# A change to a kernel

A Trainium2 kernel in raw Bass. Each change is traced through the code before it is run; then its result is given, and at the end why.

## The inputs

From the reference program:

~~~python
D_MODEL = 1024
BATCH = 1
SEQ = 256
DEPTH = 2
DA_HEADS = 4
DA_HEAD_DIM = 64
DA_WIDTH = DA_HEADS * 2 * DA_HEAD_DIM
CONV_CH = 512
CONV_WIDTH = 31
SB_HEADS = 8
SB_HEAD_DIM = 64
SB_WIDTH = SB_HEADS * SB_HEAD_DIM
N_BRANCH = 3
Q_BLOCK = 128
ROPE_THETA = 10000.0
MAX_POS_OFFSET = 1024
EPS = 1e-6
NEG_INF = -1e30
IN_SIZES = (DA_WIDTH, DA_WIDTH, DA_WIDTH, 2 * CONV_CH, SB_WIDTH, SB_WIDTH, SB_WIDTH, N_BRANCH * D_MODEL)
IN_COLS = sum(IN_SIZES)
IN_SPLITS = tuple(int(v) for v in np.cumsum(IN_SIZES)[:-1])
N_EXPERTS = 64
TOP_K = 8
N_GROUPS = 8
TOPK_GROUPS = 4
EXPERT_FF = 256
SHARED_FF = 256
ROUTED_SCALE = 2.5
EXPERT_BLOCK = 128
CTX_LEN = 256
GRID_W = 64
N_EVEN = (DEPTH + 1) // 2
N_ODD = DEPTH // 2
M_HEADS = 4
M_HEAD_DIM = D_MODEL // M_HEADS
M_WIDTH = M_HEADS * M_HEAD_DIM
M_CHUNK = 128
M_CONV = 3
P_WINDOWS = (2, 4, 8, 16)
P_GROUPS = len(P_WINDOWS)
P_GROUP_DIM = D_MODEL // P_GROUPS
P_WIDTH = P_GROUPS * P_GROUP_DIM
AB_WIDTH = M_WIDTH + P_WIDTH
def setup_inputs(seed=0):
    out = dict(first_inputs(seed))
    for name, value in second_inputs(seed + 1).items():
        if name != "x":
            out[name + "_2"] = value
    return out
def setup_inputs(seed=0):
    import zlib
    import numpy as np
    out = dict(_drawn_inputs(seed))
    spreads = {}
    factors = {'norm_mix_g': 4.078,
     'qn_g': 5.141,
     'kn_g': 6.735,
     'lam_q1': 4.167,
     'lam_k1': 6.063,
     'subln_g': 4.576,
     'b_dw': 5.315,
     'conv_ln_g': 6.273,
     'conv_ln_b': 8.0,
     'b_proj_b': 5.381,
     'g_pre_2': 3.778,
     'g_post_2': 7.163,
     'ab_mnorm_2': 22.421,
     'ab_pool_scale_2': 8.0,
     'c_sink_2': 64.0,
     'lam_q2': 2.858}
    for name, (base, spread) in spreads.items():
        noise = np.random.default_rng([zlib.crc32(name.encode()), seed]).standard_normal(out[name].shape)
        drawn = base * np.exp(spread * noise) if base else spread * noise
        out[name] = __import__('jax').numpy.asarray(drawn.astype(out[name].dtype))
    for name, factor in factors.items():
        out[name] = (out[name] * factor).astype(out[name].dtype)
    return out
~~~

## The kernel

This version passes the check below. Parts that the changes do not touch are left out, as marked.

~~~python
import math
from contextlib import ExitStack
import numpy as np
import concourse.bass as bass
from concourse import mybir
F32 = mybir.dt.float32
I32 = mybir.dt.int32
U32 = mybir.dt.uint32
ALU = mybir.AluOpType
ACT = mybir.ActivationFunctionType
AX = mybir.AxisListType.X
P = 128
D = 1024
NEG = -1.0e30
# ... lines 15 to 20 stand in the diff
MORE = 36
FIXED = 6
ALONE = 2
# ... lines 24 to 41 left out
def passes():
    out, at = [], {1: FIXED, 2: FIXED + ALONE, 4: NARROW}
    for p, n in enumerate(ORDER):
        first = 2 * p
        if first >= FIXED:
            first = at[n]
# ... lines 48 to 55 left out
def make_consts():
    p = np.arange(P)
    cols = []
    at = [0]
# ... lines 60 to 84 left out
    before = np.where(p[:, None] < p[None, :], 0.0, NEG)
# ... lines 86 to 122 left out
        self.sem, self.name, self.table, self.ps, self.n = sem, name, table, ps, 0
# ... lines 124 to 131 left out
    def also(self, *key):
        assert key not in self.table, key
        self.table[key] = (self.sem, self.n)
    def all(self):
        return self.sem, self.n
class Kit:
    def __init__(self, nc, ctx, I, consts, out):
        self.nc, self.ctx, self.I, self.consts, self.out = nc, ctx, I, consts, out
        self.te, self.ac, self.ve, self.gp, self.sp = nc.tensor, nc.scalar, nc.vector, nc.gpsimd, nc.sync
        self.ev, self.ps = {}, {}
        self.pe = Signal(self.sem("matmul_done"), "pe", self.ev, self.ps)
        self.act = Signal(self.sem("act_done"), "act", self.ev, self.ps)
        self.dve = Signal(self.sem("dve_done"), "dve", self.ev, self.ps)
        self.pool = Signal(self.sem("pool_done"), "pool", self.ev, self.ps)
# ... lines 146 to 156 left out
        self.items, self.flat = [], {}
# ... lines 158 to 161 left out
    def bank(self, *until, only=None):
        if only is None:
            only = self.rot[self.turn % len(self.rot)]
            self.turn += 1
        for key in self.until[only]:
            sem, value = yield key
            if self.te_seen.get(sem.name, 0) < value:
                self.te.wait_ge(sem, value)
                self.te_seen[sem.name] = value
        self.until[only] = until
        return self.banks[only]
    def plan(self, key, units, parts, place=None):
# ... lines 174 to 178 left out
        if self.over or (self.need is not None and self.need not in K.ev):
# ... lines 180 to 186 left out
def run(K, programs, lasting=()):
# ... lines 188 to 195 left out
def step(stream):
    got = None
    while True:
        try:
            key = stream.send(got)
        except StopIteration:
            return False
        if key == PAUSE:
            return True
        got = yield key
def pause(n):
    for _ in range(n):
        yield PAUSE
def meet(K, eng, own, name, wait=True):
# ... lines 210 to 212 left out
            sem, value = yield ("end", name, other)
            if value > 0 and not (other == "pe" and own.name == "pe"):
                eng.wait_ge(sem, value)
def products(te, o, pairs, first=True, last=True, lax=False):
    for i, (l, r) in enumerate(pairs):
        ins = te.matmul(o, l, r, start=(first and i == 0), stop=(last and i == len(pairs) - 1), skip_group_check=lax)
    return ins
class Arena:
    def __init__(self, K, at=0):
        self.K, self.at = K, at
# ... lines 223 to 232 left out
def memory(K):
    nc, ctx = K.nc, K.ctx
    late = CONST_COLS["band"][0]
    K.cst = K.sb("cst", [P, late + 2048])
    K.cst_place = K.cst[:, late:late + 2048]
    K.ring_t = K.sb("ring", [P, UNITS * UNIT])
    K.x_halves = K.sb("xT", [P, 2, 8, 256])
    K.xT = K.x_halves[:, 1]
    K.hT = K.sb("hT", [P, 4096])
    K.par = K.sb("par", [P, 938])
    K.by_rank = [K.sb("by_rank", [P, EXPERTS])[:, :].bitcast(I32)] * LAYERS
    K.ar = K.sb("ar", [P, AR_COLS])
    K.banks = [ctx.enter_context(nc.psum_tensor(f"ps{i}", [P, 512], F32)) for i in range(8)]
    K.wdw = [K.sb(f"wdw{l}", [P, 124]) for l in range(LAYERS)]
    K.pmisc = K.sb("pmisc", [P, P])
    K.cosT, K.sinT = K.sb("cosT", [P, 256]), K.sb("sinT", [P, 256])
    K.landed = [K.sem(f"ring_landed{i}") for i in range(2 * UNITS)]
    K.mod_kept = [nc.dram_tensor(f"mod_kept{i}", (8, D), F32).ap() for i in range(4)]
    K.s_more = [[K.sem(f"more_landed{l}{i}") for i in range(2)] for l in range(LAYERS)]
    K.more = [[Signal(K.sem(f"more_{n}{l}"), n, K.ev, K.ps) for n in ("pe", "act", "dve")] for l in range(LAYERS)]
    K.h = K.hT[:, 0:2048].rearrange("p (k t) -> p k t", k=8)
    K.merged = K.hT[:, 2048:4096].rearrange("p (k t) -> p k t", k=8)
    K.ident, K.ones = C(K, "ident"), C(K, "ones")
    at = [0]
# ... lines 257 to 261 left out
    K.craw = col(24).rearrange("p (c k) -> p c k", c=3)
    K.cact = col(24).rearrange("p (c k) -> p c k", c=3)
    K.bmod = [col(48).rearrange("p (j k) -> p j k", j=6) for _ in range(LAYERS)]
    K.bmod2 = [col(24).rearrange("p (j k) -> p j k", j=3) for _ in range(2)]
    K.gmix, K.gffn, K.gpre, K.gpost = [[col(8) for _ in range(2)] for _ in range(4)]
    K.brow = [col(64) for _ in range(LAYERS)]
    K.bgate, K.sink = col(4), col(16)
    K.mods = [col(48).rearrange("p (c j k) -> p c j k", c=1, j=6) for _ in range(LAYERS)]
    K.mods2 = [col(48).rearrange("p (c j k) -> p c j k", c=2, j=3) for _ in range(2)]
    K.neglam, K.sublnS = [[col(1) for _ in range(LAYERS)] for _ in range(2)]
    K.lams, K.lexp = col(4), col(4)
    K.amix, K.affn = [[col(8) for _ in range(LAYERS)] for _ in range(2)]
    K.sc2, K.gt2 = [[col(16).rearrange("p (s k) -> p s k", s=2) for _ in range(2)] for _ in range(2)]
    K.e_x, K.t_x = [[col(MORE)] * LAYERS for _ in range(2)]
    K.e_int = [col(1).bitcast(I32) for _ in range(LAYERS)]
    K.n_int = [col(1).bitcast(I32) for _ in range(LAYERS)]
    K.ctx_st = col(4)
# ... lines 279 to 281 left out
def k_major(flat, n, k=8):
    return flat[:, 0:k * n].rearrange("p (k n) -> p k n", k=k)
def places(l):
# ... lines 285 to 287 left out
    for p, of in enumerate(PASS):
# ... lines 289 to 294 left out
        for name, free in (("up", up), ("down", down)):
            for r, _ in of:
                place = min(free, key=lambda k: free[k][0])
# ... lines 298 to 303 left out
def ring_plan(K):
    I = K.I
    def cols(key, w, c0, n, units):
# ... lines 307 to 325 left out
    def experts(l):
        where = K.where[l]
        wide = [("proj_ps", l, 2, 7), ("mod", *later_parts(l)[-1])]
        first = {"wide": wide, "x": [("merged", l, 0, 7)], "h": [("h_turned", l, 1, 1)],
                 "consts": [("used", "down", 0, K.where[0]["consts"][1])] if l else []}
        for p, of in enumerate(PASS):
# ... lines 332 to 334 left out
            for name in ("up", "down"):
                for r, _ in of:
                    (kind, u), before = where[name, r]
                    if name == "up":
                        parts = [(lambda f: f[:, 0:UNIT], ("w1", 8)), (lambda f: f[:, UNIT:2 * UNIT], ("w3", 8))]
                    else:
                        parts = [(lambda f: f[:, 0:UNIT], ("w2", 2))]
                    if kind in ("slot", "half", "last"):
                        place = kind, u
                    else:
                        place = views(name, kind, u), [("used", before[0], l, before[1])] if before else first[kind]
# ... lines 346 to 351 left out
    for l in range(LAYERS):
# ... lines 353 to 360 left out
        for key in later_parts(l)[:BESIDE]:
            mod(*key)
        for b, n in enumerate(("w_proj_a", "w_proj_b", "w_proj_c")):
# ... lines 364 to 368 left out
        for q in range(2):
            half(("out", l, q), I["w_out"][l], q)
# ... lines 371 to 376 stand in the diff
    for g in range(4):
        cols(("pin", g), abw, 5 * D + g * 256, 256, 1)
        cols(("pgate", g), abw, 6 * D + g * 256, 256, 1)
# ... lines 380 to 385 stand in the diff
    for j in range(4):
        cols(("cq", j), cw, j * 256, 256, 1)
    cols(("ckv",), cw, D, 512, 2)
    cols(("cz",), cw, D + 512, D, 4)
    rows(("cout",), I["c_w_out_2"][0], 8, 4)
    pos, live, base = 0, [], None
    K.loads = []
    def ring(key, pos, units, parts):
        nonlocal live
        under = [x for x in live if x[0] < pos + units and pos < x[1]]
        live = [x for x in live if x not in under] + [(pos, pos + units, key)]
# ... lines 397 to 405 stand in the diff
        elif place[0] == "slot":
            base = (pos + 1) // 2 if base is None else base
            pos = ring(key, 2 * ((base + place[1]) % 5), units, parts)
        elif place[0] == "half":
            ring(key, 2 * ((base + 4) % 5) + place[1], units, parts)
        else:
            ring(key, UNITS - 1, units, parts)
# ... lines 413 to 415 left out
def sp_program(K):
# ... lines 417 to 422 left out
    for n, (key, under, parts) in enumerate(K.loads):
# ... lines 424 to 426 left out
        for event in under:
            sp.wait_ge(*(yield event))
        k = n % len(landed)
        for dst, src in parts:
            if key[0] in ("up", "down") and key[2] < EXPERTS:
                src = expert_weights(K, key[1], expert.get(key[1:], key[2]), *src)
            sp.dma_start(dst, src).then_inc(landed[k], 16)
# ... lines 434 to 441 left out
    arena = Arena(K, 10360)
    K.rows, K.lamrow, K.posi = arena(3, P), arena(8, 64), arena(256)
    K.posf, K.ang, K.rn, K.wrap = [arena(256) for _ in range(4)]
    K.rt0 = arena(2, 1024)
    K.xin = K.hT[:, 0:2048].rearrange("p (i d) -> p i d", i=2)
    I = K.I
    K.misc, at = [], 0
    K.misc_rows = []
# ... lines 450 to 467 left out
    K.n_rows = at
    K.PM = {k: K.pmisc[:, o:o + n] for k, o, n in K.misc}
def act_params(K):
    ac, I = K.ac, K.I
# ... lines 472 to 475 left out
def pool_params(K):
    I = K.I
    K.gp.wait_ge(*(yield ("ring", "mod", 0, 1, 1)))
    def load(dst, src, slow=False):
        K.gp.dma_start(dst, src, allow_slow_non_contiguous=slow).then_inc(K.s_par, 16)
# ... lines 481 to 484 left out
    for dst, src in K.misc_rows:
# ... lines 486 to 497 left out
        for dst, n in ((K.gpre, "g_pre_2"), (K.gpost, "g_post_2")):
# ... lines 499 to 504 left out
def late_consts(K):
    late = CONST_COLS["band"][0]
    K.gp.wait_ge(*(yield ("used", *K.where[1]["consts"][:1], 1, K.where[1]["consts"][1])))
    K.gp.dma_start(K.cst[:, late:K.consts.shape[1]], K.consts[:, late:]).then_inc(K.s_late, 16)
def pe_mod_rows(K, name, l, j, col, only=None):
    te = K.te
# ... lines 511 to 524 left out
    te, rows = K.te, pe_mod_rows(K, "mod", 0, j, first_cond(K))
# ... lines 526 to 541 left out
    for key in early_parts(l)[n:n + 1]:
# ... lines 543 to 550 left out
def act_mod_row(K, l, n):
    parts = early_parts(l) + later_parts(l)
    for q in range(2):
        K.ac.wait_ge(*(yield ("mod_ps", *parts[n], q)))
# ... lines 555 to 559 left out
def pe_mod_later(K, l, n0, n1, bank=None):
    for name, q, j in later_parts(l)[n0:n1]:
        col = first_cond(K) if name == "mod" else (lambda kk: K.cact2[:, kk, :])
        yield from pe_mod_rows(K, name, q, j, col, only=bank)
def act_mod_later(K, l, n0, n1):
    first = len(early_parts(l))
    for n in range(n0, min(n1, len(later_parts(l)))):
        yield from act_mod_row(K, l, first + n)
def pool_mods(K, l, n0, n1):
    gp, parts = K.gp, early_parts(l) + later_parts(l)
    for n in range(n0, min(n1, len(parts))):
        key = parts[n]
# ... lines 572 to 583 left out
    ve = K.ve
# ... lines 585 to 611 left out
def act_mod_first(K, j):
    for q in range(2):
        K.ac.wait_ge(*(yield ("mod_ps", "mod", 0, j, q)))
        dst = K.rt0[:, j, :].rearrange("p (k f) -> p f k", k=8)[:, q * 64:(q + 1) * 64, :]
# ... lines 616 to 618 left out
    te = K.te
# ... lines 620 to 627 left out
    ac = K.ac
# ... lines 629 to 636 left out
def dve_mod_first(K, j):
    part = K.mods[0][:, 0, j, :]
# ... lines 639 to 648 left out
    te = K.te
# ... lines 650 to 658 left out
    ac = K.ac
# ... lines 660 to 668 left out
    ve, own = K.ve, K.dve.all
# ... lines 670 to 712 left out
def act_norm_sum(K, tag, c0, n, sq, r, before, table=True):
    ac = K.ac
# ... lines 715 to 718 left out
        for key in before(k):
# ... lines 720 to 724 left out
    ac.activation(r, r, ACT.Exp, scale=-0.5).then_inc(*K.act("rstd", tag))
# ... lines 726 to 732 left out
def act_norm(K, tag, c0, n, h, shift, sq, r, before, table=True):
# ... lines 734 to 740 left out
        ins = K.te.matmul(b[:, 0:n], K.ones, sq[:, k, :], start=(k == 0), stop=(k == 7))
    ins.then_inc(*K.pe("norm_sum", tag, ps=b))
def dve_norm(K, tag, c0, n, h, scale, r):
    ve = K.ve
# ... lines 745 to 753 left out
def layer_memory(K):
    arena = Arena(K)
    K.sq8, K.r1 = arena(8, 256), arena(256)
    arena = Arena(K)
    K.qR, K.kR = arena(4, 256), arena(4, 256)
    K.va, K.vc = arena(2, 512), arena(2, 512)
    K.hpad, K.acc = arena(4, 286), arena(4, 256)
    K.qc, K.kc = K.merged[:, 0:4, :], K.merged[:, 4:8, :]
    keep = arena.at
    K.q_raw, K.q_sq, K.q_t1, K.q_r = [[arena(2, 256) for _ in range(2)] for _ in range(4)]
    arena = Arena(K, keep)
    K.oa, K.oc = arena(4, 256), arena(4, 256)
    K.diff = [dict(s=arena(2, 256), a=arena(256), st=arena(8), at=arena(3, P), o=arena(256)) for _ in range(2)]
# ... lines 767 to 770 left out
    room = arena(256)
# ... lines 772 to 920 left out
def dve_projections(K, l):
# ... lines 922 to 942 left out
    for it in range(4):
        turned, pr = (K.qR, K.kR)[it // 2], it % 2
        r, t1, raw = K.q_r[it % 2], K.q_t1[it % 2], K.q_raw[it % 2]
# ... lines 946 to 1322 left out
def moe_memory(K):
# ... lines 1324 to 1353 left out
    room = K.more_pick.rearrange("p b a n -> p (b a n)")
# ... lines 1355 to 1766 left out
def choose(K, dve, lists, x0, s):
    ve, iota = K.ve, C(K, "iota")[:, 0:SLOTS]
    one, at = K.more_one, K.more_at
    pick = K.more_pick.rearrange("p b a (i e) -> p b a i e", i=2)
    posm, mk, e_x, t_x = lists
    for b in range(2):
# ... lines 1773 to 1775 left out
        for a, src in enumerate((posm, mk)):
# ... lines 1777 to 1780 left out
            dst = at[:, b, :] if a == 0 else K.more_tok_w[:, b, :, 1]
# ... lines 1782 to 1787 left out
def dve_listing(K, l):
    ve, own = K.ve, K.dve.all
    nb, t1, se, nrow, over = K.nb, K.t1, K.se, K.nrow[0:MORE, :], K.over[0:MORE, :]
    row = C(K, "row")[0:MORE, :]
    found, first, none, t2 = [K.listed[0:MORE, n, 0:1] for n in range(2)] + [K.listed[0:MORE, n, 1:2] for n in range(2)]
# ... lines 1793 to 1906 left out
def sp_load_more(K, l, x):
# ... lines 1908 to 1910 left out
    for dst, n, k in ((a[:, 0, :], "w1", 8), (a[:, 1, :], "w3", 8), (b, "w2", 2)):
        src = K.I[n][l][bass.ds(e, 1), :, :].rearrange("a (p k) f -> p (a k f)", k=k)
        sp.dma_start(dst, src).then_inc(K.s_more[l][x % 2], 16)
# ... lines 1914 to 1974 left out
def act_beyond(K, l, x):
# ... lines 1976 to 1978 left out
    ac.activation(K.x_b[:, 0:4, :], g0[:, :].rearrange("p (k s) -> p k s", k=4), ACT.Copy).then_inc(*act("b_x", l, x, 0))
    ac.wait_ge(*(yield ("b_up", l, x)))
    ac.activation(K.u_b, g1[:, 0:256], ACT.Silu).then_inc(*act("b_silu", l, x))
    ac.wait_ge(*(yield ("b_down", l, x, 0)))
    ac.activation(K.o_b[:, 0:512], o0[:, :], ACT.Copy).then_inc(*act("b_o", l, x, 0))
# ... lines 1984 to 2000 left out
def act_sum(K, l):
    for i in range(2):
        for q in range(2):
            K.ac.activation(K.y_s[:, i, q * 512:(q + 1) * 512], K.banks[2 * i + q][:, :],
                            ACT.Copy).then_inc(*K.act("y", l, i, q))
# ... lines 2006 to 2016 left out
def dve_sum(K, l):
    for k in range(8):
        K.ve.wait_ge(*(yield ("y_turned", l, k)))
# ... lines 2020 to 2025 stand in the diff
    spare = K.ym.rearrange("p k t -> p (k t)")
    K.g16 = spare[:, 0:512]
    K.gates = spare[:, 512:2560].rearrange("p (j t) -> p j t", j=4)
    K.scan = spare[:, 2560:3584].rearrange("p (j t) -> p j t", j=2)
    K.aR = spare[:, 3584:4096]
    after_y = arena.at
    K.nM = [arena(512) for _ in range(2)]
    K.acol, K.ecol = arena(4, 2, 4), arena(4, 2, 4)
    keep = arena.at
    K.pad = [arena(2, 272) for _ in range(2)]
    K.lev = [arena(2, 272) for _ in range(2)]
    K.dif = [arena(2, 512) for _ in range(2)]
    K.pool_gate = [arena(512) for _ in range(2)]
    arena = Arena(K, keep)
    K.vaug = arena(4, 257)
# ... lines 2041 to 2047 stand in the diff
    rows, more = [arena(512) for _ in range(4)], K.cst[:, recip:recip + 768]
    K.Cd = [[(rows[0], 0), (rows[1], 0), (more[:, 0:256], 256), (more[:, 512:640], 384)],
# ... lines 2050 to 2052 left out
    K.ab_gain, _, K.h_tok = arena(2, 1024), arena(512), [arena(1024) for _ in range(2)]
    K.ab_add, K.ab_sq = arena(1024), arena(1024)
    K.ab_st = arena(4, 8)
    flat = K.x_halves.rearrange("p s k t -> p (s k t)")
    K.x_tok, K.ctx_tok = [flat[:, n:n + 2048].rearrange("p (i d) -> p i d", i=2) for n in (0, 2048)]
# ... lines 2058 to 2060 left out
    K.at1 = [arena(256) for _ in range(2)]
    K.head = [dict(s=arena(2, 512), p=arena(2, 4, P), st=arena(8, 2)) for _ in range(2)]
    K.neg_sink = arena(16)
# ... lines 2064 to 2069 stand in the diff
    for q in range(2):
        dve_scale(K, K.sc2[l][:, q, :], K.mods2[l][:, q, 1, :], K.gpre[l])
        K.ve.tensor_tensor(K.gt2[l][:, q, :], K.mods2[l][:, q, 2, :], K.gpost[l], ALU.mult).then_inc(*K.dve())
    K.dve.also("scales2", l)
    K.ve.wait_ge(*K.dve.all())
def pe_scan(K):
    te, h = K.te, K.h2
    w = K.flat["gates",][:, 0:128].rearrange("p (k n) -> p k n", k=8)
    b = yield from K.bank(("g16",))
    te.wait_ge(*(yield ("ring", "gates")))
    products(te, b[0:16, :], [(w[:, kk, :], h[:, kk, :]) for kk in range(8)]).then_inc(*K.pe("g16_ps", ps=b))
# ... lines 2081 to 2098 left out
def act_scan(K):
# ... lines 2100 to 2102 left out
    ac.activation(K.g16[0:16, :], K.ps["g16_ps",][0:16, :], ACT.Copy).then_inc(*K.act("g16"))
# ... lines 2104 to 2109 left out
    for d in range(2):
# ... lines 2111 to 2122 left out
        ac.activation(K.acol[:, :, d, :], ps[:, 0:16].rearrange("p (j h) -> p j h", j=4),
                      ACT.Copy).then_inc(*K.act("acol", d))
# ... lines 2125 to 2127 left out
def dve_scans(K, d, dst, src, op, init):
    ve = K.ve
    if d == 0:
        ve.tensor_tensor_scan(dst, src, src, init, op, ALU.bypass).then_inc(*K.dve())
        return
    for s in range(2):
# ... lines 2134 to 2136 left out
        ve.tensor_tensor_scan(o, a, a, init if s == 0 else dst[:, 0:1], op, ALU.bypass).then_inc(*K.dve())
def dve_scan(K):
# ... lines 2139 to 2141 left out
    for d in range(2):
# ... lines 2143 to 2145 left out
        ve.scalar_tensor_tensor(lf, lf, 0.0, e, ALU.min, ALU.subtract).then_inc(*K.dve())
# ... lines 2147 to 2151 left out
        ve.tensor_tensor(K.aR[0:4, :], li, B, ALU.subtract).then_inc(*K.dve())
# ... lines 2153 to 2155 left out
        ve.wait_ge(*own())
        ve.tensor_scalar(nM, nM, -1.0, None, ALU.mult).then_inc(*K.dve())
        ve.wait_ge(*own())
# ... lines 2159 to 2164 stand in the diff
    for name, tag in (("pin", "pool_in"), ("pgate", "pool_gate")):
        w = k_major(K.flat[name, 0], 256)
        te.wait_ge(*(yield ("ring", name, 0)))
        te.wait_ge(*(yield ("ctx_h", 7)))
        for c in range(2):
            b = begun[name, c] = yield from K.bank((tag, 0, c))
            products(te, b[:, 0:256], [(w[:, kk, c * P:(c + 1) * P], K.hc[:, kk, :]) for kk in range(8)])
        if name == "pin":
            yield from pe_norm(K, ("second", 0), 256, K.sq8)
# ... lines 2174 to 2217 stand in the diff
def act_pools(K):
    ac = K.ac
    yield from act_norm(K, ("second", 0), 256, 256, K.h2[:, :, 256:512], [K.mods2[0][:, 1, 0, :]], K.sq8, K.r1,
# ... lines 2221 to 2242 stand in the diff
def dve_pools(K):
    ve, own = K.ve, K.dve.all
    ve.wait_ge(K.s_late, 16)
# ... lines 2246 to 2254 stand in the diff
                ve.wait_ge(*own())
                if lv == 0:
# ... lines 2257 to 2269 left out
                ve.wait_ge(*(yield ("mixed_ps", g - 2, 1)))
            ve.tensor_tensor(segments(K.dif[g % 2][:, c, :]), o[:, :, 8:264], p[:, :, 8:264],
# ... lines 2272 to 2277 stand in the diff
            ve.scalar_tensor_tensor(K.yp[:, 2 * g + c, :], K.ps["mixed_ps", g, c][:, :],
                                    K.PM["pscale"][:, 2 * g + c:2 * g + c + 1],
                                    K.pool_gate[c], ALU.mult, ALU.mult).then_inc(*K.dve("yp", g, c))
            yield from step(scan)
    while (yield from step(scan)):
        pass
def pool_pools(K):
    K.gp.wait_ge(*(yield ("y_turned", 1, 7)))
    K.gp.wait_ge(*(yield ("ctx_h", 7)))
    K.gp.tensor_copy(K.h2[:, :, 0:256], K.hc).then_inc(*K.pool("ctx_kept"))
    K.gp.wait_ge(*(yield ("h", ("second", 0), 7, 0)))
# ... lines 2289 to 2294 stand in the diff
        lo, hi = i * P, (i + 1) * P
        if d == 0:
# ... lines 2297 to 2309 left out
            out.append(r)
    return out
# ... lines 2312 to 2326 stand in the diff
    te.wait_ge(*(yield ("ring", "o", hd)))
    for j in range(4):
        if j % 2 == 0:
            b = yield from K.bank(("o_gate", hd, j // 2), only=4 + j // 2)
        products(te, b[:, (j % 2) * 256:(j % 2) * 256 + 256],
                 [(h[:, kk, j * P:(j + 1) * P], w[:, kk, :]) for kk in range(8)]).then_inc(*K.pe("o_ps", hd, j, ps=b))
        yield PAUSE
    K.pe.also("used", "o", hd)
    w = k_major(K.flat["z", hd], 256)
    te.wait_ge(*(yield ("ring", "z", hd)))
    for c in range(2):
        b = yield from K.bank(("z_gate", hd, c), only=6 + c)
        for half in range(2):
            cols = slice(half * 256, half * 256 + 256)
# ... lines 2341 to 2359 left out
def act_tokens(K):
    K.ac.wait_ge(*(yield ("x_back", 1, 4)))
    for i in range(2):
        for k0 in (0, 4):
            dst = K.x_tok[:, i, :].rearrange("p (d k) -> p k d", k=8)[:, k0:k0 + 4, :]
            K.ac.activation(dst, K.ps["x_back", i, k0][:, :].rearrange("p (k t) -> p k t", k=4),
                            ACT.Copy).then_inc(*K.act("x_tok", i, k0))
def pe_heads(K):
    te, h = K.te, K.h2
    yield from meet(K, te, K.pe, "pools")
# ... lines 2370 to 2381 stand in the diff
            b = yield from K.bank(("v", hd, j))
            products(te, b[:, 0:256], [(h[:, kk, j * P:(j + 1) * P], w[:, kk, :])
                                       for kk in range(8)]).then_inc(*K.pe("v_ps", hd, j, ps=b))
        K.pe.also("used", "v", hd)
# ... lines 2386 to 2391 left out
        for i in range(4):
            t0 = 0 if i < 2 else 256
            b = yield from K.bank(("scores", hd, 0, i), ("scores", hd, 1, i))
            if i == 0:
                te.wait_ge(*(yield ("k_conv_done", hd)))
# ... lines 2397 to 2416 left out
        while (yield from step(outer)):
# ... lines 2418 to 2421 left out
def act_heads(K):
    ac = K.ac
    yield from meet(K, ac, K.act, "pools")
# ... lines 2425 to 2440 stand in the diff
                ac.wait_ge(*(yield ("v_ones",)))
            ac.activation(K.vaug[:, j, 0:256], K.ps["v_ps", hd, j][:, 0:256], ACT.Copy).then_inc(*K.act("v", hd, j))
# ... lines 2443 to 2464 left out
        for q in range(2):
            ac.wait_ge(*(yield ("z_ps", hd, 2 * q + 1)))
            ac.activation(K.zT[:, q, :], K.ps["z_ps", hd, 2 * q][:, :], ACT.Silu).then_inc(*K.act("z_gate", hd, q))
# ... lines 2468 to 2473 left out
def dve_finish(K, hd):
    for c in range(2):
        K.ve.wait_ge(*(yield ("hs_turned", hd, c)))
        K.ve.wait_ge(*(yield ("z_gate", hd, c)))
        K.ve.scalar_tensor_tensor(K.ym[:, 2 * hd + c, :], K.ps["hs_turned", hd, c][:, :],
                                  K.PM["mnorm"][:, 2 * hd + c:2 * hd + c + 1], K.zT[:, c, :], ALU.mult,
                                  ALU.mult).then_inc(*K.dve("ym", hd, c))
def dve_heads(K):
    ve, own, cv = K.ve, K.dve.all, K.PM["conv"]
# ... lines 2483 to 2502 stand in the diff
            ve.wait_ge(*(yield ("nM_ps", hd, d)))
            if hd > 0:
# ... lines 2505 to 2515 left out
        for d in range(2):
            for j in range(4):
# ... lines 2518 to 2528 left out
                ins.then_inc(*K.dve("hs", hd, d, j))
        ve.wait_ge(*own())
        ve.wait_ge(*(yield ("o_gate", hd, 1)))
        ve.tensor_tensor(K.hs, K.hs, K.oh, ALU.mult).then_inc(*K.dve("hs_gated", hd))
# ... lines 2533 to 2537 left out
        for j in range(4):
            ve.tensor_scalar(K.hs[:, j, :], K.hs[:, j, :], K.ss8[:, 4 + j:5 + j], None, ALU.mult).then_inc(*K.dve())
        K.dve.also("hs_normed", hd)
    yield from dve_finish(K, 3)
# ... lines 2542 to 2554 stand in the diff
def pe_about_half(K, t, j):
    y, w = (K.ym, K.yp)[j], k_major(K.flat["about", j], D)
    for q in range(2):
# ... lines 2558 to 2561 left out
        ins = products(K.te, b[:, :], [(y[:, c, of_about(t)], w[:, c, q * 512:(q + 1) * 512]) for c in range(8)],
                       first=(j == 1), last=(j == 0), lax=True)
# ... lines 2564 to 2614 left out
def act_next_h(K, s):
    for n in (0, 2):
        K.ac.wait_ge(*(yield ("h_turned2", s, n)))
        for k in (2 * n, 2 * n + 1):
            src = K.ps["h_turned2", s, n][:, (k % 2) * 256:(k % 2) * 256 + 256]
            K.ac.activation(K.h2[:, k, s * 256:(s + 1) * 256], src, ACT.Identity, bias=K.mods2[1][:, s, 0, k:k + 1],
                            scale=K.sc2[1][:, s, k:k + 1]).then_inc(*K.act("h", ("second", 1), k, s))
def dve_next_h(K, s):
    for n in (1, 3):
        K.ve.wait_ge(*(yield ("h_turned2", s, n)))
        for k in (2 * n, 2 * n + 1):
            src = K.ps["h_turned2", s, n][:, (k % 2) * 256:(k % 2) * 256 + 256]
            K.ve.tensor_scalar(K.h2[:, k, s * 256:(s + 1) * 256], src, K.sc2[1][:, s, k:k + 1], K.mods2[1][:, s, 0, k:k + 1],
                               ALU.mult, ALU.add).then_inc(*K.dve("h", ("second", 1), k, s))
# ... lines 2629 to 2638 left out
def dve_about_norm(K, t):
# ... lines 2640 to 2646 left out
    for q in range(2):
        cols = slice(q * 512, (q + 1) * 512)
# ... lines 2649 to 2667 left out
def pool_about(K):
# ... lines 2669 to 2671 left out
    for n, dst in ((1, K.ab_gain[:, 1, :]), (0, K.ab_gain[:, 0, :]), (2, K.gain.rearrange("p q d -> p (q d)"))):
        gp.dma_start(dst, K.gain_row[n].partition_broadcast(P)).then_inc(K.s_gains[n], 16)
    for t in range(4):
        if t == 2:
            gp.wait_ge(K.s_tok, 16)
        for q in range(2):
            cols = slice(q * 512, (q + 1) * 512)
            x = tokens_of(K, t)[:, cols]
            gp.wait_ge(*(yield ("ab_scaled", t, q)))
            gp.tensor_tensor(x, x, K.ab_add[:, cols], ALU.add).then_inc(*K.pool("ab_new", t, q))
def pe_attention_start(K):
    te, h = K.te, K.h2
    hx = h[:, :, 256:512]
    for n in range(8):
# ... lines 2686 to 2689 left out
        for kk in range(8):
            if n == 0:
                te.wait_ge(*(yield ("h", ("second", 1), kk, 1)))
# ... lines 2693 to 2744 left out
def dve_attention_start(K):
    ve = K.ve
    for n, dst in enumerate(turned_pairs(K)):
        t1 = K.at1[n % 2]
# ... lines 2749 to 2802 left out
def pe_half(K, i, own_bank, bk):
    te, M = K.te, K.head[i]
    s, p, cols = M["s"], M["p"], slice(i * P, (i + 1) * P)
# ... lines 2806 to 2859 left out
def dve_half(K, i):
# ... lines 2861 to 2864 left out
    for ch in range(8):
# ... lines 2866 to 2889 left out
        cols = slice(i * P, (i + 1) * P)
# ... lines 2891 to 3060 left out
~~~

## The check

Each version is built for the chip and then run in the instruction-level simulator with its race detector on. The run must end, and the outputs must be finite and agree with the reference within bounds. A version can fail by a data race, a semaphore race, a deadlock, NaN or inf, wrong values, a read of memory that it has not written, or a refusal by the build. The simulator fills memory that was never written with NaN and refuses most reads of bytes that still belong to an earlier tile.

## Change 1, to the kernel above

~~~diff
--- before.py
+++ after.py
@@ -15,6 +15,7 @@
 EPS = 1e-6
 UNIT = 2048
 UNITS = 11
+SECOND_UNITS = 6
 LAYERS = 2
 EXPERTS = 64
 SLOTS = 64
@@ -371,6 +372,7 @@
         cols(("router", l), I["w_router"][l], 0, EXPERTS, 1)
         shared(l)
         experts(l)
+    small = [len(K.items), None]
     abw = I["ab_w_in_2"][0]
     cols(("gates",), abw, 7 * D, 16, 1)
     rows(("poolw",), I["ab_pool_w_2"][0].rearrange("g c d -> (g c) d"), 8, 1)
@@ -380,6 +382,7 @@
     for h in range(4):
         for n, b in (("q", 0), ("k", 1), ("v", 2), ("o", 3), ("z", 4)):
             cols((n, h), abw, b * D + h * 256, 256, 1)
+    small[1] = len(K.items)
     for j in (1, 0):
         rows(("about", j), I["ab_w_out_2"][0, j * D:(j + 1) * D, :], 8, 4)
     cw = I["c_w_in_2"][0]
@@ -397,9 +400,14 @@
         K.flat[key] = K.ring_t[:, pos * UNIT:(pos + units) * UNIT]
         K.loads.append((key, [("used", *x[2]) for x in under], [(dst(K.flat[key]), src) for dst, src in parts]))
         return pos + units
-    for key, units, parts, place in K.items:
+    for n, (key, units, parts, place) in enumerate(K.items):
+        if n == small[1]:
+            live = [x for x in live if x[0] < SECOND_UNITS] + [(SECOND_UNITS, UNITS, ("sums",))]
         if place is None:
-            pos, base = ring(key, pos if pos + units <= UNITS else 0, units, parts), None
+            start, end = (2 if key[0] in ("pin", "pgate") else 0), (SECOND_UNITS if small[0] <= n < small[1] else UNITS)
+            if n == small[0]:
+                pos = 0
+            pos, base = ring(key, pos if pos + units <= end else start, units, parts), None
         elif not isinstance(place[0], str):
             K.flat[key] = place[0]
             K.loads.append((key, place[1], [(dst(place[0]), src) for dst, src in parts]))
@@ -2020,6 +2028,16 @@
         o, x = K.banks[4 + k // 2][:, (k % 2) * 256:(k % 2) * 256 + 256], K.xT[:, k, :]
         K.ve.scalar_tensor_tensor(x, o, K.mods[l][:, 0, 5, k:k + 1], x, ALU.mult, ALU.add).then_inc(*K.dve("res", l, k))
 def second_memory(K):
+    room, at = K.ring_t[:, SECOND_UNITS * UNIT:], [0]
+    def sums(*shape):
+        n = math.prod(shape)
+        at[0] += n
+        a = room[:, at[0] - n:at[0]]
+        return a if len(shape) == 1 else a.rearrange("p (a b) -> p a b", a=shape[0])
+    K.h_sums = [sums(4, 256) for _ in range(4)]
+    K.w_sums = [[sums(4, P) for _ in range(4)] for _ in range(2)]
+    K.part1, K.part2, K.part3 = sums(256), sums(256), sums(256)
+    upad = sums(2, 258)
     K.h2 = K.hT[:, :].rearrange("p (k t) -> p k t", k=8)
     arena = Arena(K)
     K.yp, K.ym = arena(8, 512), arena(8, 512)
@@ -2041,7 +2059,7 @@
     K.qT, K.kT = arena(2, 512), arena(2, 512)
     K.oh = K.kT.rearrange("p a t -> p (a t)").rearrange("p (j e) -> p j e", j=4)
     K.zT = K.qT
-    K.hs, K.upad = arena(4, 256), arena(2, 258)
+    K.hs, K.upad = arena(4, 256), [arena(2, 258), upad]
     causal, recip = CONST_COLS["causal"][0], CONST_COLS["recip"][0]
     K.dm = [K.ym[:, 7, :].rearrange("p (j t) -> p j t", j=4),
             K.cst[:, causal:causal + 512].rearrange("p (j t) -> p j t", j=4)]
@@ -2064,6 +2082,8 @@
     K.gain, K.an = arena(2, 512), arena(2, 4)
     K.gain_row = K.nc.dram_tensor("gain_row", (3, D), F32).ap()
     K.ay = K.hT[:, 0:2048].rearrange("p (i d) -> p i d", i=2)
+def segments_at(a, n):
+    return [a[:, t, n:n + 256] for t in range(2)]
 def segments(a):
     return a.rearrange("p (s t) -> p s t", s=2)
 def dve_scales2(K, l):
@@ -2159,6 +2179,88 @@
         ve.tensor_tensor(e, nM, B, ALU.subtract).then_inc(*K.dve("scanned", d))
         yield PAUSE
         yield PAUSE
+BLOCKS = [(n, g) for g in range(1, 4) for n in ("pin", "pgate")] + [(n, hd) for hd in range(4) for n in ("q", "k")]
+def quarters(w):
+    return [[w[:, 4 * k:4 * k + 4, c * P:(c + 1) * P] for k in range(2)] for c in range(2)]
+def pool_h_sums(K):
+    gp, h, own = K.gp, K.h2, K.pool.all
+    low, high = [[h[:, 4 * k:4 * k + 4, t * 256:(t + 1) * 256] for t in range(2)] for k in range(2)]
+    t1, t2, t3, t4 = K.h_sums
+    gp.tensor_tensor(t1, low[1], low[0], ALU.subtract).then_inc(*K.pool())
+    gp.tensor_tensor(t3, high[1], low[1], ALU.subtract).then_inc(*K.pool())
+    gp.wait_ge(*own())
+    gp.tensor_tensor(t2, high[1], t1, ALU.subtract).then_inc(*K.pool())
+    gp.wait_ge(*own())
+    gp.tensor_tensor(t4, high[0], t2, ALU.subtract).then_inc(*K.pool("h_sums"))
+def pool_w_sums(K, block):
+    gp, n = K.gp, BLOCKS.index(block)
+    (a11, a12), (a21, a22) = quarters(k_major(K.flat[block], 256))
+    s1, s2, s3, s4 = K.w_sums[n % 2]
+    gp.wait_ge(*(yield ("ring", *block)))
+    if n >= 2:
+        gp.wait_ge(*(yield ("used", *BLOCKS[n - 2])))
+    gp.tensor_tensor(s1, a21, a22, ALU.add).then_inc(*K.pool())
+    gp.tensor_tensor(s3, a11, a21, ALU.subtract).then_inc(*K.pool())
+    gp.wait_ge(*K.pool.all())
+    gp.tensor_tensor(s2, s1, a11, ALU.subtract).then_inc(*K.pool())
+    gp.wait_ge(*K.pool.all())
+    gp.tensor_tensor(s4, a12, s2, ALU.subtract).then_inc(*K.pool("w_sums", *block))
+def pe_seven(K, block, beside=None):
+    te, h, n = K.te, K.h2, BLOCKS.index(block)
+    (a11, a12), (a21, a22) = quarters(k_major(K.flat[block], 256))
+    s1, s2, s3, s4 = K.w_sums[n % 2]
+    t1, t2, t3, t4 = K.h_sums
+    ctx0, ctx1, x1 = h[:, 0:4, 0:256], h[:, 4:8, 0:256], h[:, 4:8, 256:512]
+    def product(b, w, x, first, event):
+        ins = products(te, b[:, 0:256], [(w[:, k, :], x[:, k, :]) for k in range(4)], first=first, last=True, lax=not first)
+        ins.then_inc(*K.pe(event, *block, ps=b[:, 0:256]))
+    one = yield from K.bank(("c11", *block))
+    te.wait_ge(*(yield ("ring", *block)))
+    product(one, a11, ctx0, True, "p1")
+    two = yield from K.bank(("part2", *block))
+    te.wait_ge(*(yield ("h_sums",)))
+    te.wait_ge(*(yield ("w_sums", *block)))
+    product(two, s2, t2, True, "p6")
+    if beside:
+        yield from step(beside)
+        yield from step(beside)
+    three = yield from K.bank(("c21", *block))
+    product(three, s3, t3, True, "p7")
+    four = yield from K.bank(("c12", *block))
+    product(four, s1, t1, True, "p5")
+    if beside:
+        yield from step(beside)
+    te.wait_ge(*(yield ("part1", *block)))
+    product(one, a12, ctx1, False, "p2")
+    if beside:
+        yield from step(beside)
+    te.wait_ge(*(yield ("part3", *block)))
+    product(three, a22, t4, False, "p4")
+    te.wait_ge(*(yield ("c22", *block)))
+    product(four, s4, x1, False, "p3")
+    K.pe.also("used", *block)
+def act_part1(K, block):
+    n = BLOCKS.index(block)
+    K.ac.wait_ge(*(yield ("p1", *block)))
+    if n > 0:
+        K.ac.wait_ge(*(yield ("part2", *BLOCKS[n - 1])))
+    K.ac.activation(K.part1, K.ps["p1", *block], ACT.Copy).then_inc(*K.act("part1", *block))
+def dve_seven(K, block, dst):
+    ve, own, ps = K.ve, K.dve.all, K.ps
+    ve.wait_ge(*own())
+    ve.wait_ge(*(yield ("part1", *block)))
+    ve.wait_ge(*(yield ("p6", *block)))
+    ve.tensor_tensor(K.part2, K.part1, ps["p6", *block], ALU.add).then_inc(*K.dve("part2", *block))
+    ve.wait_ge(*own())
+    ve.wait_ge(*(yield ("p7", *block)))
+    ve.tensor_tensor(K.part3, K.part2, ps["p7", *block], ALU.add).then_inc(*K.dve("part3", *block))
+    ve.wait_ge(*own())
+    ve.wait_ge(*(yield ("p5", *block)))
+    ve.tensor_tensor(dst[1][1], K.part3, ps["p5", *block], ALU.add).then_inc(*K.dve("c22", *block))
+    ve.wait_ge(*(yield ("p4", *block)))
+    ve.tensor_tensor(dst[1][0], K.part2, ps["p4", *block], ALU.add).then_inc(*K.dve("c21", *block))
+    ve.wait_ge(*(yield ("p3", *block)))
+    ve.tensor_tensor(dst[0][1], K.part2, ps["p3", *block], ALU.add).then_inc(*K.dve("c12", *block))
 def pe_pools(K):
     te, h = K.te, K.h2
     begun = {}
@@ -2174,44 +2276,34 @@
     scan = pe_scan(K)
     pw = k_major(K.flat["poolw",], 256)
     for g in range(4):
-        w = k_major(K.flat["pin", g], 256)
+        for name, tag in (("pin", "pin_ps"), ("pgate", "pgate_ps")):
+            if g > 0:
+                yield from pe_seven(K, (name, g), scan if name == "pgate" else None)
+                continue
+            w = k_major(K.flat[name, 0], 256)
+            for c in range(2):
+                b = begun[name, c]
+                for kk in range(8):
+                    if (name, c) == ("pin", 0):
+                        te.wait_ge(*(yield ("h", ("second", 0), kk, 0)))
+                    ins = te.matmul(b[:, 256:512], w[:, kk, c * P:(c + 1) * P], h[:, kk, 256:512], start=(kk == 0),
+                                    stop=(kk == 7))
+                ins.then_inc(*K.pe(tag, 0, c, ps=b))
+                if (name, c) == ("pin", 0):
+                    te.wait_ge(*(yield ("ctx_kept",)))
+                yield from step(scan)
+                if name == "pin":
+                    yield from step(scan)
+            K.pe.also("used", name, 0)
         for c in range(2):
-            if g == 0:
-                b, cols = begun["pin", c], slice(256, 512)
-            else:
-                b, cols = (yield from K.bank(("pool_in", g, c))), slice(0, 512)
-            if c == 0 and g > 0:
-                te.wait_ge(*(yield ("ring", "pin", g)))
-            for kk in range(8):
-                if g == 0 and c == 0:
-                    te.wait_ge(*(yield ("h", ("second", 0), kk, 0)))
-                ins = te.matmul(b[:, cols], w[:, kk, c * P:(c + 1) * P], h[:, kk, cols], start=(kk == 0), stop=(kk == 7))
-            ins.then_inc(*K.pe("pin_ps", g, c, ps=b))
-            if g == 0 and c == 0:
-                te.wait_ge(*(yield ("ctx_kept",)))
-            if c == 1:
-                K.pe.also("used", "pin", g)
-            yield from step(scan)
-            yield from step(scan)
-        w = k_major(K.flat["pgate", g], 256)
-        for c in range(2):
-            if g == 0:
-                b, cols = begun["pgate", c], slice(256, 512)
-            else:
-                b, cols = (yield from K.bank(("pool_gate", g, c))), slice(0, 512)
-            if c == 0 and g > 0:
-                te.wait_ge(*(yield ("ring", "pgate", g)))
-            products(te, b[:, cols], [(w[:, kk, c * P:(c + 1) * P], h[:, kk, cols])
-                                      for kk in range(8)]).then_inc(*K.pe("pgate_ps", g, c, ps=b))
-            if c == 1:
-                K.pe.also("used", "pgate", g)
             b = yield from K.bank(("yp", g, c))
             if g == 0 and c == 0:
                 te.wait_ge(*(yield ("ring", "poolw")))
             te.wait_ge(*(yield ("dif", g, 1)))
             products(te, b[:, :], [(pw[:, 2 * g + cc, c * P:(c + 1) * P], K.dif[g % 2][:, cc, :])
                                    for cc in range(2)]).then_inc(*K.pe("mixed_ps", g, c, ps=b))
-            yield from step(scan)
+            if g > 0:
+                yield from step(scan)
     K.pe.also("used", "poolw")
     while (yield from step(scan)):
         pass
@@ -2221,22 +2313,37 @@
                         lambda k: (("res", 1, k), ("res", 1, k + 1)))
     scan = act_scan(K)
     for g in range(4):
-        for c in range(2):
-            n = 2 * g + c
-            ac.wait_ge(*(yield ("pin_ps", g, c)))
-            if n < 2:
-                ac.wait_ge(*(yield ("pads_zero",)))
-            else:
-                ac.wait_ge(*(yield ("dif", (n - 2) // 2, n % 2)))
-            ac.activation(K.pad[n % 2][:, :, 8:264], segments(K.ps["pin_ps", g, c][:, :]),
-                          ACT.Copy).then_inc(*K.act("pool_in", g, c))
+        for c in range(2) if g == 0 else ():
+            ac.wait_ge(*(yield ("pin_ps", 0, c)))
+            ac.wait_ge(*(yield ("pads_zero",)))
+            ac.activation(K.pad[c][:, :, 8:264], segments(K.ps["pin_ps", 0, c][:, :]),
+                          ACT.Copy).then_inc(*K.act("pool_in", 0, c))
             yield from step(scan)
             yield from step(scan)
-        for c in range(2):
-            ac.wait_ge(*(yield ("pgate_ps", g, c)))
-            if g > 0:
-                ac.wait_ge(*(yield ("yp", g - 1, c)))
-            ac.activation(K.pool_gate[c], K.ps["pgate_ps", g, c][:, :], ACT.Silu).then_inc(*K.act("pool_gate", g, c))
+        if g > 0:
+            yield from act_part1(K, ("pin", g))
+            ac.wait_ge(*(yield ("p2", "pin", g)))
+            ac.wait_ge(*(yield ("dif", g - 1, 0)))
+            ac.activation(K.pad[0][:, 0, 8:264], K.ps["p2", "pin", g],
+                          ACT.Copy).then_inc(*K.act("pool_in", g, 0))
+            K.act.also("c11", "pin", g)
+            yield from step(scan)
+            yield from step(scan)
+            yield from act_part1(K, ("pgate", g))
+            yield from step(scan)
+            yield from step(scan)
+            ac.wait_ge(*(yield ("p2", "pgate", g)))
+            ac.wait_ge(*(yield ("yp", g - 1, 0)))
+            ac.activation(K.pool_gate[0][:, 0:256], K.ps["p2", "pgate", g],
+                          ACT.Silu).then_inc(*K.act("c11", "pgate", g))
+            for c, part, key in ((1, slice(0, 512), "c21"), (0, slice(256, 512), "c12")):
+                ac.wait_ge(*(yield (key, "pgate", g)))
+                ac.activation(K.pool_gate[c][:, part], K.pool_gate[c][:, part],
+                              ACT.Silu).then_inc(*K.act("pool_gate", g, c))
+                yield from step(scan)
+        for c in range(2) if g == 0 else ():
+            ac.wait_ge(*(yield ("pgate_ps", 0, c)))
+            ac.activation(K.pool_gate[c], K.ps["pgate_ps", 0, c][:, :], ACT.Silu).then_inc(*K.act("pool_gate", 0, c))
             yield from step(scan)
     while (yield from step(scan)):
         pass
@@ -2246,9 +2353,12 @@
     yield from dve_norm(K, ("second", 0), 256, 256, K.h2[:, :, 256:512], [K.sc2[0][:, 1, :]], K.r1)
     scan = dve_scan(K)
     for g in range(4):
+        if g > 0:
+            yield from dve_seven(K, ("pin", g), [segments_at(K.pad[c], 8) for c in range(2)])
         for c in range(2):
-            p = K.pad[(2 * g + c) % 2]
-            ve.wait_ge(*(yield ("pool_in", g, c)))
+            p = K.pad[c]
+            if g == 0 or c == 0:
+                ve.wait_ge(*(yield ("pool_in", g, c)))
             src, lo, hi = p, 1, 272
             for lv in range(g + 1):
                 o = K.lev[lv % 2]
@@ -2272,6 +2382,8 @@
                              ALU.subtract).then_inc(*K.dve("dif", g, c))
             yield from step(scan)
             yield from step(scan)
+        if g > 0:
+            yield from dve_seven(K, ("pgate", g), [(K.pool_gate[c][:, 0:256], K.pool_gate[c][:, 256:512]) for c in range(2)])
         for c in range(2):
             ve.wait_ge(*(yield ("mixed_ps", g, c)))
             ve.wait_ge(*(yield ("pool_gate", g, c)))
@@ -2289,6 +2401,9 @@
     for i in range(2):
         K.gp.memset(K.pad[i], 0.0).then_inc(*K.pool())
     K.pool.also("pads_zero")
+    pool_h_sums(K)
+    for block in BLOCKS[:7]:
+        yield from pool_w_sums(K, block)
 def taken(d):
     out = []
     for i in range(4):
@@ -2312,15 +2427,6 @@
 def decayed(K, d, i, t0, t1):
     tile, first = K.Cd[d][i]
     return tile[:, t0 - first:t1 - first]
-def pe_project(K, n, hd, c):
-    w = k_major(K.flat[n, hd], 256)
-    b = yield from K.bank(("m_conv", n, hd, c))
-    if c == 0:
-        K.te.wait_ge(*(yield ("ring", n, hd)))
-    products(K.te, b[:, :], [(w[:, kk, c * P:(c + 1) * P], K.h2[:, kk, :])
-                             for kk in range(8)]).then_inc(*K.pe("m_ps", n, hd, c, ps=b))
-    if c == 1:
-        K.pe.also("used", n, hd)
 def pe_outer(K, hd):
     te, h = K.te, K.h2
     w = k_major(K.flat["o", hd], 256)
@@ -2370,12 +2476,12 @@
     K.rot, K.turn = [0, 1, 2, 3], 0
     yield from pe_tokens(K)
     for hd in range(4):
-        for c in range(2):
-            yield from pe_project(K, "q", hd, c)
+        yield from pe_seven(K, ("q", hd))
         if hd > 0:
             yield from pe_finish(K, hd - 1)
-        for c in range(2):
-            yield from pe_project(K, "k", hd, c)
+        yield from pe_seven(K, ("k", hd))
+        if hd == 3:
+            K.pe.also("used", "sums")
         w = k_major(K.flat["v", hd], 256)
         te.wait_ge(*(yield ("ring", "v", hd)))
         for j in range(4):
@@ -2425,16 +2531,13 @@
     yield from act_tokens(K)
     for hd in range(4):
         for n in ("q", "k"):
-            for c in range(2):
-                ac.wait_ge(*(yield ("m_ps", n, hd, c)))
-                if (n, c) == ("q", 0):
-                    for key in (("upads_zero",), ("k_conv_done", hd - 1) if hd else ("upads_zero",)):
-                        ac.wait_ge(*(yield key))
-                else:
-                    ac.wait_ge(*(yield ("convolved", hd, *(("q", 0) if (n, c) == ("q", 1) else
-                                                          ("q", 1) if (n, c) == ("k", 0) else ("k", 0)))))
-                ac.activation(K.upad[:, :, 1:257], segments(K.ps["m_ps", n, hd, c][:, :]),
-                              ACT.Copy).then_inc(*K.act("m_conv", n, hd, c))
+            yield from act_part1(K, (n, hd))
+            ac.wait_ge(*(yield ("p2", n, hd)))
+            if (n, hd) == ("q", 0):
+                ac.wait_ge(*(yield ("upads_zero",)))
+            else:
+                ac.wait_ge(*(yield ("convolved", *(("q", hd) if n == "k" else ("k", hd - 1)), 0)))
+            ac.activation(K.upad[0][:, 0, 1:257], K.ps["p2", n, hd], ACT.Copy).then_inc(*K.act("c11", n, hd))
         for j in range(4):
             ac.wait_ge(*(yield ("v_ps", hd, j)))
             if j == 0 and hd == 0:
@@ -2483,20 +2586,22 @@
     yield from meet(K, ve, K.dve, "pools")
     dve_scales2(K, 1)
     for hd in range(4):
-        if hd > 0:
-            yield from dve_finish(K, hd - 1)
-        ve.wait_ge(*own())
         for n in ("q", "k"):
+            ve.wait_ge(*(yield ("upads_zero",)))
+            yield from dve_seven(K, (n, hd), [segments_at(K.upad[c], 1) for c in range(2)])
+            if n == "q" and hd > 0:
+                yield from dve_finish(K, hd - 1)
+            ve.wait_ge(*own())
+            ve.wait_ge(*(yield ("c11", n, hd)))
             for c in range(2):
                 ch = (0 if n == "q" else 8) + hd * 2 + c
                 o = segments((K.qT if n == "q" else K.kT)[:, c, :])
-                ve.wait_ge(*(yield ("m_conv", n, hd, c)))
-                ve.tensor_scalar(o, K.upad[:, :, 0:256], cv[:, ch:ch + 1], None, ALU.mult).then_inc(*K.dve())
+                ve.tensor_scalar(o, K.upad[c][:, :, 0:256], cv[:, ch:ch + 1], None, ALU.mult).then_inc(*K.dve())
                 for j in (1, 2):
                     ve.wait_ge(*own())
-                    ve.scalar_tensor_tensor(o, K.upad[:, :, j:j + 256], cv[:, 16 * j + ch:16 * j + ch + 1], o, ALU.mult,
+                    ve.scalar_tensor_tensor(o, K.upad[c][:, :, j:j + 256], cv[:, 16 * j + ch:16 * j + ch + 1], o, ALU.mult,
                                             ALU.add).then_inc(*K.dve())
-                K.dve.also("convolved", hd, n, c)
+                K.dve.also("convolved", n, hd, c)
         K.dve.also("k_conv_done", hd)
         for d in range(2):
             tri = C(K, "tri_f" if d == 0 else "tri_b").unsqueeze(1).to_broadcast([P, 4, P])
@@ -2542,13 +2647,17 @@
 def pool_heads(K):
     gp = K.gp
     yield from meet(K, gp, K.pool, "pools")
-    gp.memset(K.upad, 0.0).then_inc(*K.pool("upads_zero"))
+    for u in range(2):
+        gp.memset(K.upad[u], 0.0).then_inc(*K.pool())
+    K.pool.also("upads_zero")
     gp.memset(K.vaug[:, :, 256:257], 1.0).then_inc(*K.pool("v_ones"))
     gp.wait_ge(*(yield ("x_back", 1, 4)))
     gp.dma_start(K.ctx_tok, K.I["ctx_2"][0].rearrange("(i p) d -> p i d", p=P)).then_inc(K.s_tok, 16)
     gp.wait_ge(*(yield ("scales2", 1)))
     for n, col in enumerate((K.gt2[0][:, 0, :], K.gt2[0][:, 1, :], K.gt2[1][:, 1, :])):
         gp.dma_start(by_feature(K.gain_row[n]), col).then_inc(K.s_rows, 16)
+    for block in BLOCKS[7:]:
+        yield from pool_w_sums(K, block)
 def of_about(t):
     c = (2, 3, 0, 1)[t] * P
     return slice(c, c + P)
~~~

### Trace

1. Hunks, in order.
 - `SECOND_UNITS = 6` splits the 11-unit ring.
 - `ring_plan`: `small` marks the items from `gates` up to the last head weight. They stay in units 0 to 5; at `small[1]` a `("sums",)` entry over units 6 to 10 enters `live`.
 - `second_memory`: `K.h_sums`, `K.w_sums`, `K.part1..3` and a second `upad` are carved from ring units 6 to 10.
 - `segments_at`, `BLOCKS`, `pool_h_sums`, `pool_w_sums`, `pe_seven`, `act_part1` and `dve_seven` compute a block with seven half products in four banks.
 - `pe_pools`, `act_pools`, `dve_pools` and `pool_pools` use them for g = 1..3.
 - `pe_project` goes; the `*_heads` functions use `pe_seven` for q and k; `("used", "sums")` is signalled on PE.
 - `pool_heads` clears both upads and forms the remaining weight sums.

2. Is the algebra right? With A = weight quarters and B = h quarters: `s1`=A21+A22, `s2`=s1-A11, `s3`=A11-A21, `s4`=A12-s2; `t1`=B12-B11, `t2`=B22-t1, `t3`=B22-B12, `t4`=B21-t2, the negative of the usual term. Part2 = A11·B11 + s2·t2 and part3 = part2 + s3·t3. C22 = part3 + s1·t1. C21 = part2 + (s3·t3 + A22·t4), which is right for the negated `t4`. C12 = part2 + (s1·t1 + s4·B22). C11 = p1 + p2. All four are correct.

3. Space in the room, in columns: h_sums 4·1024 = 4096 (0 to 4096); w_sums 8·512 = 4096 (to 8192); parts 768 (to 8960); `upad` 516 (to 9476). The room is 5·2048 = 10240. It fits. The parts and `upad[1]` therefore lie in unit 10.

4. PSUM accumulation. `one` gets p1 with start, ACT reads it (`part1`), and PE waits `("part1", *block)` before adding p2. `three` waits `part3` before p4; `four` waits `c22` before p3. Nothing else starts in those banks between. The Trainium skill's PSUM page says a matmul without `first_mm` adds where the bit is set, and the same 256 columns were written just before. Each bank is released by `c11`, `part2`, `c21` or `c12`, the last reader in each case. This part closes.

5. Part tiles. ACT rewrites `part1` only after `("part2", *BLOCKS[n - 1])`, its only reader. DVE owns `part2` and `part3`, and `dve_seven` opens with `ve.wait_ge(*own())`. For `upad[0]`, ACT waits `("convolved", "k", hd - 1, 0)` or `("convolved", "q", hd, 0)`, and those names match `K.dve.also("convolved", n, hd, c)`. `pool_gate[0][:, 0:256]` waits `yp`, and `pad[0]` waits `dif`. The in-place Silu on `pool_gate[1]` waits `c21`, which DVE issues after `c22` on the same counter. These accesses are ordered.

6. Ring positions: gates 0, poolw 1, pin0 2, pgate0 3, pin1 4, pgate1 5, pin2 2, pgate2 3, pin3 4, pgate3 5. Then `pos` is 6 and start is 0: q0 0, k0 1, v0 2, o0 3, z0 4, q1 5, k1 0 and so on. Of the twenty head items, z3 is number 19, at 19 mod 6 = 1, so `pos` becomes 2. Z2 is at 2, q3 at 3, k3 at 4, v3 at 5. A weight's `used` on PE follows PE's wait on `w_sums`, so Pool's reads of that unit are also covered.

7. At `small[1]`, about1 takes units 2 to 5, after used z2, q3, k3 and v3. About0 has 2 + 4 = 6, and 6 + 4 ≤ 11, so it takes 6 to 9 under `("used", "sums")`. The line `live = [x for x in live if x not in under] + ...` drops the whole (6, 11) entry. Cq0 then has `pos` 10 and 10 + 1 ≤ 11, so it takes unit 10 with an empty `under`. It writes 8·256 = 2048 columns there, over room columns 8192 to 10240, `upad[1]` included.

8. Who still uses unit 10 then? The last use is DVE's convolution of k3, c = 1, reading `K.upad[c][:, :, 0:256]` and the two shifted views. The SP waits before cq0 are PE's `used` events up to v3 and `("used", "sums")`, raised after p3 of k3. V3 takes the four banks in turn, so its j = 3 waits `c12` of k3. That orders the DVE writes and the part reads, but nothing later. The convolution is issued after `c12`, and no printed wait takes `("convolved", "k", 3, 1)` or `k_conv_done` to SP before cq0. The DMA write and the DVE reads are unordered. Lines 424 to 426 of `sp_program` are left out and could hold another wait; the printed plan gives none.

9. Pool's new read of the context half. `pool_pools` issues `K.gp.tensor_copy(K.h2[:, :, 0:256], K.hc).then_inc(*K.pool("ctx_kept"))`, then waits `("h", ("second", 0), 7, 0)`, issues two memsets, and enters `pool_h_sums`. The first instruction there, `gp.tensor_tensor(t1, low[1], low[0], ALU.subtract)`, reads `h[:, 0:4, 0:256]`, bytes of that copy. No `gp.wait_ge(*own())` stands between. Does the `h` event imply the copy has finished? It marks writes to columns 256 to 512, and PE waits `ctx_kept` only after its own wait on h, so no printed dependence runs through the copy. On silicon each Q7 core takes its own partitions in order, and the GPSIMD page names the hazard for different cores. The check still asks for an ordering of accesses; the function itself places `own()` waits between t1 and t2. This is a second unordered pair, a read after write, met earlier than step 8, if the detector counts same-engine pairs.

10. Remaining places. Pool's q0 sums in `BLOCKS[:7]` need ring q0, which waits only for used gates, signalled in the scan; no cycle shows. K0 waits used poolw and pgate3, both before the meet. Pool operands are all SBUF, so no PSUM rule is touched. The scan steps inside `pe_seven` sit before its `part1` wait; the waits inside the scan generators are partly left out, so a cycle cannot be decided there.

11. Weighing: the arithmetic, banks and space hold. The missing wait on Pool's own copy is met first, at the start of the second part; the cq0 load over `upad[1]` follows at head 3. Both are accesses that no printed semaphore orders. The forecast is a data race.

Verdict before the run: it fails with a data race (chance of passing: 12 in 100).

### Result

The version failed with a data race.

~~~text
RaceCondition: Single-core race (core 0)
READ(hT) without proper synchronization with prior op WRITE(hT) which is Pool instruction #106, but this READ is only synchronized with Pool instructions through #85.
Prior Instruction I-19502 :  PL TensorCopy wait:S[act_done]>=557 out=[dt.float32@hT_set:[[4096, 128], [512, 8], [1, 256]]] in=[dt.float32@xT_set:[[4096, 128], [1, 2048]]]  update:S[pool_done]++1
Current Instruction I-19566 :  PL TensorTensor out=[dt.float32@ring_set+12288:[[22528, 128], [1, 1024]]] in=[dt.float32@hT_set+256:[[4096, 128], [512, 4], [1, 256]], dt.float32@hT_set:[[4096, 128], [512, 4], [1, 256]]] op=AluOpType.subtract  update:S[pool_done]++1
~~~

## Trying a fix

Step 9 found this fault: Pool's `TensorCopy` I-19502, Pool instruction #106, writes `K.h2[:, :, 0:256]`, and I-19566 reads `low[0]` in `pool_h_sums` with Pool synchronized only through #85. An `own()` wait must precede that read. Step 8's `cq` 0 load over `upad[1]` has the same lack and is mended too.

~~~diff
--- before.py
+++ after.py
@@ -403,5 +403,6 @@
     for n, (key, units, parts, place) in enumerate(K.items):
         if n == small[1]:
-            live = [x for x in live if x[0] < SECOND_UNITS] + [(SECOND_UNITS, UNITS, ("sums",))]
+            live = [x for x in live if x[0] < SECOND_UNITS] + [(SECOND_UNITS, UNITS - 1, ("sums",)),
+                                                               (UNITS - 1, UNITS, ("upad",))]
         if place is None:
             start, end = (2 if key[0] in ("pin", "pgate") else 0), (SECOND_UNITS if small[0] <= n < small[1] else UNITS)
@@ -2187,4 +2188,5 @@
     low, high = [[h[:, 4 * k:4 * k + 4, t * 256:(t + 1) * 256] for t in range(2)] for k in range(2)]
     t1, t2, t3, t4 = K.h_sums
+    gp.wait_ge(*own())
     gp.tensor_tensor(t1, low[1], low[0], ALU.subtract).then_inc(*K.pool())
     gp.tensor_tensor(t3, high[1], low[1], ALU.subtract).then_inc(*K.pool())
@@ -2604,4 +2606,6 @@
                 K.dve.also("convolved", n, hd, c)
         K.dve.also("k_conv_done", hd)
+        if hd == 3:
+            K.dve.also("used", "upad")
         for d in range(2):
             tri = C(K, "tri_f" if d == 0 else "tri_b").unsqueeze(1).to_broadcast([P, 4, P])
~~~

The first wait covers the copy and both memsets, all issued earlier on Pool. About0 still takes units 6 to 9 after the PE's sums event; cq0 in unit 10 now waits for the last k3 convolution, whose inputs never need cq0, so no cycle arises. The convolution also follows every read of the part tiles. The remaining risk is a second race hidden in the new head or scan code, where several waits are left out. Chance of passing: 70 in 100.

The patched version passed the check.

The run confirms that the reported read is now ordered and that no other race or deadlock shows; the patched version was not run on a chip. It cures the fault that the check reported. The wait at `t1` also holds for the two pad memsets, which `t1` does not read. The split entry keeps about0 behind PE's event alone and makes cq0 wait for DVE. No run tested either mend alone, so the result does not prove that the second was needed. Its need also rests on lines 424 to 426 of `sp_program`, which are left out and could hold another wait.

## Why change 1 failed

The deciding rule comes from the message: queue order on Pool does not count as completion for the check, so a wait or an explicit drain must order a read after Pool's own write. The earlier kernel had the same copy, but no Pool reader followed in the printed code; PE, which did read those columns, waited for `ctx_kept`.

On a chip, the GPSIMD page of the Trainium skill names the hazard for partitions that a different core wrote, and says a core starts the next instruction after finishing its share. Both instructions cover 128 partitions from the same start, so each core reads what it wrote itself. This pair is likely an objection of the checker only; not run on a chip.

The trace in hindsight. The forecast was right, and step 9 decided it with the reported pair. Its doubt whether same-engine pairs count is settled by the message.

Step 10 is false in "K0 waits used poolw and pgate3": k0 takes unit 1, which held only `poolw`; pgate3 lay in unit 5, which q1 takes. The order that the step assumed still holds, because the event of `poolw` comes later on PE's counter than the one of pgate3. Its "The scan steps inside `pe_seven` sit before its `part1` wait" is false too: three do, but a fourth `yield from step(beside)` comes after that wait and the p2 product, before the `part3` wait. Its "used gates, signalled in the scan" rested on left-out lines. The cycle it left open did not appear in the run of the patched version.

Step 8's second fault follows from the printed plan, unless the left-out lines of `sp_program` hold another wait; the run of the failing version stopped at the first race and did not report it. The patched version does not have it: unit 10 has its own entry, `("upad",)`, whose `used` event DVE raises after the last convolution of head 3, and SP waits for it before cq0.

To carry over. When a change gives an engine a new read of bytes that the same engine wrote earlier, look for an explicit drain of that engine between the two, or a semaphore wait that orders them: on its own counter, or on an event of another engine that itself came after a wait for the write. When scratch is laid over a ring, check that its release event follows the last read or write on every engine, and that every later load into those units comes behind it.
